# A change to a kernel

A Trainium2 kernel in raw Bass. Each change is traced through the code before it is run; then its result is given, and at the end why.

## The inputs

From the reference program:

~~~python
D_MODEL = 1024
BATCH = 1
SEQ = 512
DEPTH = 2
HEAD_DIM = 64
D_MIX = D_MODEL
N_HEADS_FOX = D_MIX // (2 * HEAD_DIM)
N_HEADS_DIL = D_MIX // (2 * HEAD_DIM)
D_FOX = N_HEADS_FOX * HEAD_DIM
D_DIL = N_HEADS_DIL * HEAD_DIM
N_IN = 4 * D_FOX + N_HEADS_FOX + 4 * D_DIL
PLE_DIM = 256
ROPE_THETA = 500000.0
ROPE_DIM = HEAD_DIM // 4
DILATED_PATTERNS = ((128, 1), (512, 4), (2048, 16))
BLOCK = 128
EPS = 1e-6
NEG = -1e30
FORGET_BIAS_INIT = 3.0
CHUNK = 64
N_MEM = 256
D_MIX_2 = D_MODEL
D_A = D_MIX_2 // 2
D_B = D_MIX_2 - D_A
HGRN_KDIM = 128
HGRN_HEADS = D_A // HGRN_KDIM
HGRN_VDIM = D_A // HGRN_HEADS
POOL_WINDOWS = (2, 4, 8, 16)
POOL_GROUPS = len(POOL_WINDOWS)
POOL_CH = D_B // POOL_GROUPS
D_IN = 4 * D_A + D_B
D_FF = ((8 * D_MODEL // 3) + 127) // 128 * 128
XA_HEADS = 4
XA_HEAD_DIM = D_MODEL // XA_HEADS
_drawn_inputs = setup_inputs
def setup_inputs(seed=0):
    out = dict(first_inputs(seed))
    for name, value in second_inputs(seed + 1).items():
        if name != "x":
            out[name + "_2"] = value
    return out
def setup_inputs(seed=0):
    import zlib
    import numpy as np
    out = dict(_drawn_inputs(seed))
    spreads = {}
    factors = {'b_f': 40.952,
     'qk_norm_g': 3.672,
     'ple_norm_g': 3.472,
     'xa_norm_2': 5.451,
     'mem_norm_2': 3.752}
    for name, (base, spread) in spreads.items():
        noise = np.random.default_rng([zlib.crc32(name.encode()), seed]).standard_normal(out[name].shape)
        drawn = base * np.exp(spread * noise) if base else spread * noise
        out[name] = __import__('jax').numpy.asarray(drawn.astype(out[name].dtype))
    for name, factor in factors.items():
        out[name] = (out[name] * factor).astype(out[name].dtype)
    return out
~~~

## The kernel

This version passes the check below. Parts that the changes do not touch are left out, as marked.

~~~python
from contextlib import ExitStack
import numpy as np
import concourse.bass as bass
from concourse import mybir
F32 = mybir.dt.float32
F32R = mybir.dt.float32r
I32 = mybir.dt.int32
U8 = mybir.dt.uint8
ALU = mybir.AluOpType
ACT = mybir.ActivationFunctionType
AX = mybir.AxisListType
P = 128
DEPTH = 2
SEQ = 512
NT = SEQ // P
D = 1024
KD = D // P
# ... lines 18 to 37 left out
NCHUNK = DFF // 256
# ... lines 39 to 42 left out
def constants():
# ... lines 44 to 57 left out
    first = np.concatenate([ident, fox.reshape(P, -1), dil.reshape(P, -1), upto.reshape(P, -1), inv], 1)
# ... lines 59 to 69 left out
    after = (s > t).astype(np.float32)
# ... lines 71 to 83 left out
        self.sem, self.base = sem, base
    def at(self, n):
        return self.sem, self.base + n
# ... lines 87 to 119 left out
    def gpsimd(self, pool):
        pass
# ... lines 122 to 127 left out
class Weights:
# ... lines 129 to 163 left out
    def split_hi(self, act, g):
        if g >= BLOCKS or g < self.hi_next:
            return
        assert g == self.hi_next, g
        self.hi_next += 1
        act.wait_ge(*self.loaded[g % 2].at(16 * (g // 2 + g % 2)))
        if g >= 2:
            act.wait_ge(*self.used.at(g - 1))
        act.activation(self.hi[g % 2][:], self.raw[g % 2][:], ACT.Copy).then_inc(self.hi_done.sem, 1)
    def split_lo(self, dve, g):
        if g >= BLOCKS or g < self.lo_next:
            return
        assert g == self.lo_next, g
        self.lo_next += 1
        dve.wait_ge(*self.hi_done.at(g + 1))
        dve.tensor_tensor(self.lo[g % 2][:], self.raw[g % 2][:], self.hi[g % 2][:], ALU.subtract).then_inc(self.lo_done.sem, 1)
# ... lines 180 to 190 left out
def tokens_block(pe, w, g, u, half, outs, nt=NT, ready=None, before=None):
    w.ready(pe, g)
    order = [(j, t) for j in range(4) for t in range(nt)] if ready else [(j, t) for t in range(nt) for j in range(4)]
    for j, t in order:
# ... lines 195 to 199 left out
        last = split_products(pe, outs(t), [x[:, k, t * P:(t + 1) * P] for x in u], w.part(g, j * 512, 512), k == 0, k == KD - 1)
    last.then_inc(w.used.sem, 1)
def features_block(pe, w, g, u, outs, ready=None, chunk_done=None, hooks={}):
    w.ready(pe, g)
    for f, k in [(f, k) for k in range(KD) for f in range(2)] if ready else [(f, k) for f in range(2) for k in range(KD)]:
        if ready and f == 0:
            ready(pe, k)
        last = split_products(pe, outs(f), w.part(g, k * 256 + f * P, P), [x[:, k, :] for x in u], k == 0, k == KD - 1)
        if chunk_done and f == 0 and k == KD - 1:
            last.then_inc(chunk_done.sem, 1)
        if (f, k) in hooks:
            hooks[f, k](pe)
    last.then_inc(w.used.sem, 1)
class Feed:
    def __init__(self, sig, k, u=None, gain=None, opening=False):
# ... lines 215 to 217 left out
        self.squared, self.summed = sig("x_squared", KD), sig("x_summed", KD - 1)
    def split_hi(self, act, c):
        act.wait_ge(*self.x.at(c + 1))
        act.activation(self.u[0][:, c, :], self.k.XT[:, c, :], ACT.Copy, scale=self.gain(c)).then_inc(self.hi.sem, 1)
    def square(self, act, c):
        act.wait_ge(*self.x.at(c + 1))
        if c >= 3 and self.u:
            act.wait_ge(*self.summed.at(c - 2))
        to = self.square_of(c)
        act.activation(to[:], self.k.XT[:, c, :], ACT.Square).then_inc(self.squared.sem, 1)
    def square_of(self, c):
        if c == 0:
            return self.k.total
        return self.k.sq[c % 2] if self.u else self.k.squares[c - 1]
    def split_lo(self, dve, c):
        dve.wait_ge(*self.hi.at(c + 1))
        dve.scalar_tensor_tensor(self.u[1][:, c, :], self.k.XT[:, c, :], self.gain(c), self.u[0][:, c, :],
                                 ALU.mult, ALU.subtract).then_inc(self.lo.sem, 1)
    def total(self, dve, c):
        if c == 0:
            return
        dve.wait_ge(*self.squared.at(c + 1))
        if c >= 2:
            dve.wait_ge(*self.summed.at(c - 1))
        dve.tensor_tensor(self.k.total[:], self.k.total[:], self.square_of(c)[:], ALU.add).then_inc(self.summed.sem, 1)
    def ready(self, pe, k):
        pe.wait_ge(*self.lo.at(k + 1))
class RowNorm:
    def __init__(self, sig, k, feed, bank=7, along=True):
        self.k, self.feed, self.bank = k, feed, bank
        self.summed, self.mean_ready, self.root_ready, self.ready = (
            sig(f"rows_{n}", 1) for n in ("summed", "mean", "root", "ready"))
        self.turned, self.row_ready = (sig(f"rows_{n}", 1 if along else 0) for n in ("turned", "row"))
    def sums(self, pe):
        k = self.k
        pe.wait_ge(*self.feed.summed.at(KD - 1))
        for t in range(NT):
            i = pe.matmul(k.PS[:, self.bank, t:t + 1], k.total[:, t * P:(t + 1) * P], k.ones[:, 0:1], start=True, stop=True)
        i.then_inc(self.summed.sem, 1)
    def mean(self, dve):
        k = self.k
        dve.wait_ge(*self.summed.at(1))
        dve.tensor_scalar(k.sums[:], k.PS[:, self.bank, 0:NT], 1.0 / D, EPS, ALU.mult, ALU.add)
        dve.drain()
        dve.reciprocal(k.rt[:], k.sums[:]).then_inc(self.mean_ready.sem, 1)
    def root(self, act):
        act.wait_ge(*self.mean_ready.at(1))
        act.activation(self.k.rt[:], self.k.rt[:], ACT.Sqrt).then_inc(self.root_ready.sem, 1)
    def refine(self, dve):
        k = self.k
        dve.wait_ge(*self.root_ready.at(1))
        refine(dve, k.sums[:], k.rt[:], k.scratch[:])
        dve.drain()
        dve.tensor_scalar(k.nrt[:], k.rt[:], -1.0, None, ALU.mult).then_inc(self.ready.sem, 1)
    def turn(self, pe):
        k = self.k
        pe.wait_ge(*self.ready.at(1))
        for t in range(NT):
            i = pe.transpose(k.PS[:, self.bank, t * P:(t + 1) * P], k.rt[:, t:t + 1].to_broadcast([P, P]), k.ident)
        i.then_inc(self.turned.sem, 1)
    def row(self, act):
        act.wait_ge(*self.turned.at(1))
        act.activation(self.k.R[:], self.k.PS[:, self.bank, :], ACT.Copy).then_inc(self.row_ready.sem, 1)
class Opening(Stage):
    def __init__(self, sig, k, m, feed, ins):
        self.k, self.m, self.feed, self.ins = k, m, feed, ins
# ... lines 284 to 288 left out
    def sync(self, sp):
        k, m, ins = self.k, self.m, self.ins
        sp.dma_start(k.gains1[:], ins["gains1"]).then_inc(self.gains_arrived.sem, 16)
        for c in range(4):
            k.w.load_piece(sp, c)
            sp.dma_start(k.XT[:, c, :], ins["xT"][:, c, :]).then_inc(self.x_arrived[c].sem, 16)
        for c in range(4, KD):
            sp.dma_start(k.XT[:, c, :], ins["xT"][:, c, :]).then_inc(self.x_arrived[c].sem, 16)
        k.w.load_upto(sp, 2)
        sp.dma_start(k.gains2[:], ins["gains2"]).then_inc(self.small.sem, 16)
        sp.dma_start(k.final_gain[:], ins["final"]).then_inc(self.small.sem, 16)
# ... lines 300 to 307 left out
    def scalar(self, act):
        k, m, feed = self.k, self.m, self.feed
        for c in range(KD):
# ... lines 311 to 315 left out
            act.activation(feed.u[0][:, c, :], k.XT[:, c, :], ACT.Copy, scale=feed.gain(c)).then_inc(feed.hi.sem, 1)
        k.w.split_hi(act, 1)
        for c in range(KD):
            if c >= 3:
                act.wait_ge(*feed.summed.at(c - 2))
            to = k.sq[c % 2] if c else k.total
            act.activation(to[:], k.XT[:, c, :], ACT.Square).then_inc(feed.squared.sem, 1)
        act.wait_ge(*self.small.at(16 * 6))
        act.activation(m.fa_both[:, :, 0:NH], m.fa_raw[:], ACT.Copy).then_inc(self.fa_hi.sem, 1)
    def vector(self, dve):
        k, m, feed = self.k, self.m, self.feed
        dve.memset(k.ones[:], 1.0)
# ... lines 328 to 332 left out
        for c in range(KD):
            feed.total(dve, c)
        dve.wait_ge(*self.fa_hi.at(1))
        dve.tensor_tensor(m.fa_both[:, :, NH:2 * NH], m.fa_raw[:], m.fa_both[:, :, 0:NH], ALU.subtract).then_inc(self.fa_lo.sem, 1)
class Angles(Stage):
# ... lines 338 to 344 left out
    def vector(self, dve):
# ... lines 346 to 354 left out
        dve.tensor_scalar(m.turns[:], m.ang[:], float(1 / (2 * np.pi)), 12582912.0, ALU.mult, ALU.add)
# ... lines 356 to 358 left out
        for c in (C1, C2, C3):
            dve.scalar_tensor_tensor(m.ang[:], m.turns[:], -float(c), m.ang[:], ALU.mult, ALU.add)
            dve.drain()
        dve.tensor_scalar(m.red[:], m.ang[:], float(np.pi / 2), None, ALU.add)
# ... lines 363 to 365 left out
        dve.tensor_tensor(m.red[:], m.red[:], m.over[:], ALU.add)
# ... lines 367 to 369 left out
class Residual(Stage):
    def __init__(self, sig, k, g0, u, feed, ready, aside=None):
        self.k, self.g0, self.u, self.feed, self.u_ready, self.aside = k, g0, u, feed, ready, aside
        self.first_done, self.turn, self.begun = sig("res_first", 3), None, 0
    def bank(self, c):
        return self.k.PS[:, 4 + c % 4, :]
    def begin(self, pe, c):
# ... lines 377 to 381 left out
        for f in range(2):
            i = split_products(pe, self.bank(f), self.k.w.part(self.g0, c * 256 + f * P, P), [x[:, c, :] for x in self.u],
# ... lines 384 to 386 left out
    def halves_block(self, pe):
        w, turn = self.k.w, self.turn
        def tile(c):
            for f in range(2):
                i = split_products(pe, self.bank(f), w.part(self.g0, c * 256 + f * P, P), [x[:, c, :] for x in self.u],
# ... lines 392 to 415 left out
    def vector(self, dve):
        k, feed = self.k, self.feed
        for b in range(4):
# ... lines 419 to 421 left out
            for c in (2 * b, 2 * b + 1):
# ... lines 423 to 426 left out
                dve.tensor_tensor(k.XT[:, c, :], self.bank(c), k.XT[:, c, :], ALU.add).then_inc(feed.x.sem, 1)
                feed.split_lo(dve, c)
                feed.total(dve, c)
    def tensor(self, pe):
# ... lines 431 to 435 left out
        for b in range(1 if started else 0, 4):
            if b >= 2:
                pe.wait_ge(*self.feed.x.at(2 * (b - 2) + 2))
            features_block(pe, self.k.w, self.g0 + b, self.u, lambda f: self.bank(2 * b + f),
                           ready=self.u_ready if b == 0 else None, chunk_done=self.first_done if b else None)
class TurnInTwo(Stage):
    BANKS = (6, 0, 1, 2, 0, 1, 2, 3)
    def __init__(self, sig, k, src, u, rec):
        self.k, self.src, self.u, self.rec = k, src, u, rec
        self.turned, self.hi, self.lo = sig("mix_turned", KD), sig("mix_hi", KD), sig("mix_lo", KD)
    def place(self, c):
        return (c + NT) % KD + 1
    def hi_of(self, act, c):
        act.wait_ge(*self.turned.at(self.place(c)))
        act.activation(self.u[0][:, c, :], self.k.PS[:, self.BANKS[c], :], ACT.Copy).then_inc(self.hi.sem, 1)
# ... lines 451 to 453 left out
    def turn(self, pe, t, c):
        i = pe.transpose(self.k.PS[:, self.BANKS[c], t * P:(t + 1) * P], self.src[:, t, c * P:(c + 1) * P], self.k.ident)
        if t == NT - 1:
            i.then_inc(self.turned.sem, 1)
# ... lines 458 to 473 left out
class Turn(Stage):
    BANKS = (0, 1, 2, 3, 0, 1, 2, 6)
    def __init__(self, sig, k, src, u, att):
        self.k, self.src, self.u, self.att = k, src, u, att
        self.turned, self.hi, self.lo = sig("mix_turned", KD), sig("mix_hi", KD), sig("mix_lo", KD)
    def hi_of(self, act, c):
        act.wait_ge(*self.turned.at(c + 1))
        act.activation(self.u[0][:, c, :], self.k.PS[:, self.BANKS[c], :], ACT.Copy).then_inc(self.hi.sem, 1)
# ... lines 482 to 484 left out
    def turn(self, pe, c):
        for t in range(NT):
            i = pe.transpose(self.k.PS[:, self.BANKS[c], t * P:(t + 1) * P], self.src[:, t, c * P:(c + 1) * P], self.k.ident)
        i.then_inc(self.turned.sem, 1)
# ... lines 489 to 505 left out
class HeadScores:
    def __init__(self, sig, k, m, mask):
        self.PS, self.m, self.mask = k.PS, m, mask
        self.scored, self.shifted, self.exped, self.turned = (
            sig(f"att_{n}", t) for n, t in (("scored", NH), ("shifted", NH), ("exped", NH * NT), ("turned", NH)))
        self.at = [k.PS[:, 1, 384:512], k.PS[:, 2, 0:256], k.PS[:, 1, 0:384], k.PS[:, 0, 0:512]]
# ... lines 512 to 518 left out
    def add_mask(self, dve, h):
        m = self.m
        dve.wait_ge(*self.scored.at(h + 1))
        if h >= 2:
            dve.wait_ge(*self.turned.at(h - 1))
        for t in range(NT):
            n = (t + 1) * P
            dve.tensor_tensor_reduce(out=m.S[h % 2][:, SOFF[t]:SOFF[t] + n], in0=self.at[t],
                                     in1=self.mask[:, SEQ - n:SEQ], scale=1.0, scalar=LOWEST, op0=ALU.add,
# ... lines 528 to 537 left out
class HeadsProjection(Stage):
    def __init__(self, sig, k, m, g0, u, layer, dilated, scores, opening, rows=None, u_ready=None, mixed=None, rows_free=None):
        self.k, self.m, self.g0, self.u, self.layer, self.dilated = k, m, g0, u, layer, dilated
        self.scores, self.opening, self.rows, self.u_ready, self.mixed, self.rows_free = scores, opening, rows, u_ready, mixed, rows_free
        self.z_out, self.sq_done, self.mean_ready = sig("heads_z_out", 2 * NT), sig("heads_sq_done", 2), sig("heads_mean_ready", 2)
        self.rstd_ready, self.normed, self.turned = sig("heads_rstd_ready", 2), sig("heads_normed", 2), sig("heads_turned", 2)
# ... lines 544 to 564 left out
    def gpsimd(self, pool):
        m = self.m
        pool.wait_ge(*self.rows_free[0].at(self.rows_free[1]))
        if not self.dilated:
            pool.memset(m.QT[HEAD:HEAD + 2, :, :], 1.0).then_inc(self.rows_set.sem, 1)
            pool.memset(m.KT[HEAD:HEAD + 2, :, :], 1.0).then_inc(self.rows_set.sem, 1)
        else:
            pool.memset(m.QT[HEAD:HEAD + 2, :, :], 0.0).then_inc(self.rows_set.sem, 1)
# ... lines 573 to 576 left out
    def scalar(self, act):
        k, m, w, g0 = self.k, self.m, self.k.w, self.g0
        def rows_of(bank, t):
            return k.PS[:, bank + t, :]
        def take(j):
            w.wait_used(act, g0 + 2 * j + 1)
            for t in range(NT):
                act.activation(m.zn[j][:, t * 512:(t + 1) * 512], rows_of(4 * j, t), ACT.Copy, scale=k.rt[:, t:t + 1])\
# ... lines 585 to 593 left out
        def even_heads(j):
            act.wait_ge(*self.turned.at(j + 1))
            dst, src = self.heads(j, 0)
            act.activation(dst, src, ACT.Copy, scale=self.SCALES[j]).then_inc(self.even_copied.sem, 1)
# ... lines 598 to 607 left out
        if not self.dilated:
            act.wait_ge(*self.fa_done.at(1))
            act.activation(m.fa_rows[:], k.PS[0:2 * NH, 7, :], ACT.Copy).then_inc(self.fa_row.sem, 1)
# ... lines 611 to 613 left out
            act.activation(m.fa_e[:], m.fa_e[:], ACT.Exp, scale=-1.0).then_inc(self.fa_exp.sem, 1)
# ... lines 615 to 618 left out
        if not self.dilated:
            act.wait_ge(*self.cum_done.at(1))
            act.activation(m.cum, k.PS[0:NH, 0, :], ACT.Copy).then_inc(self.cum_copied.sem, 1)
            act.activation(m.ncum[:], k.PS[0:NH, 0, :], ACT.Copy, scale=-1.0).then_inc(self.cum_copied.sem, 1)
# ... lines 623 to 630 left out
        for t in range(NT):
            act.activation(m.V[:, t, :], rows_of(4, t), ACT.Copy, scale=k.rt[:, t:t + 1]).then_inc(self.v_out.sem, 1)
# ... lines 633 to 638 left out
    def take_gates(self, act, t):
# ... lines 640 to 644 left out
        act.activation(self.m.G[:, t, :], k.PS[:, 4 + t, :], ACT.Silu, scale=k.rt[:, t:t + 1]).then_inc(self.g_out.sem, 1)
    def vector(self, dve):
        k, m, w, g0 = self.k, self.m, self.k.w, self.g0
        shape = [P, NT * NH, HEAD]
        def means(j):
            dve.wait_ge(*self.sq_done.at(j + 1))
            dve.tensor_reduce(m.sums[:], m.G[:].rearrange("p a (h d) -> p (a h) d", d=HEAD), AX.X, ALU.add)
            dve.drain()
            dve.tensor_scalar(m.sums[:], m.sums[:], 1.0 / HEAD, EPS, ALU.mult, ALU.add)
            dve.drain()
            dve.reciprocal(m.rstd[:], m.sums[:]).then_inc(self.mean_ready.sem, 1)
        def norm(j):
            n3 = m.zn[j][:].rearrange("p (a d) -> p a d", d=HEAD)
            dve.wait_ge(*self.rstd_ready.at(j + 1))
            refine(dve, m.sums[:], m.rstd[:], m.scratch[:])
# ... lines 660 to 665 left out
            if self.dilated:
# ... lines 667 to 676 left out
                dve.tensor_tensor(x2, m.rot[2][:], m.rot[3][:], ALU.add)
                dve.drain()
            dve.sem_inc(self.normed.sem, 1)
        def odd_heads(j):
            dve.wait_ge(*self.turned.at(j + 1))
# ... lines 682 to 690 left out
        if not self.dilated:
            dve.wait_ge(*self.fa_turned.at(1))
            for part in range(2):
                for t in range(NT):
                    y, a = m.fa_y[:, t * NH:(t + 1) * NH], (2 * t + part) * NH
                    i = dve.scalar_tensor_tensor(y, k.PS[:, 7, a:a + NH], k.rt[:, t:t + 1],
                                                 y if part else m.fa_bias[:, self.layer * NH:(self.layer + 1) * NH], ALU.mult, ALU.add)
# ... lines 698 to 724 left out
    def tensor(self, pe):
        k, m, w, g0, u = self.k, self.m, self.k.w, self.g0, self.u
        def turn(j):
# ... lines 728 to 732 left out
            i.then_inc(self.turned.sem, 1)
        def project(part, half, bank, before=None):
            tokens_block(pe, w, g0 + 2 * part + half, u, half, lambda t: k.PS[:, bank + t, :],
                         ready=self.u_ready if part == 0 else None, before=before)
        if self.rows:
            if g0 == 0:
                for j in range(4):
                    w.piece_ready(pe, j)
                    self.u_ready(pe, j)
                    for t in range(NT):
                        i = split_products(pe, k.PS[:, t, :], [x[:, j, t * P:(t + 1) * P] for x in u], w.part(0, j * 512, 512),
                                           j == 0, False)
# ... lines 745 to 751 stand in the diff
            pe.wait_ge(*self.rows.mean_ready.at(1))
            pe.wait_ge(*self.opening.fa_lo.at(1))
            for c in range(KD):
                both = m.fa_both[:, self.layer * KD + c, :]
                if c:
                    pe.matmul(k.PS[0:NH, 7, :], both[:, 0:NH], u[1][:, c, :], start=False, stop=False)
# ... lines 758 to 770 left out
            project(1, 0, 4, forget)
# ... lines 772 to 777 left out
            project(1, 1, 4)
            pe.wait_ge(*self.cum_copied.at(2))
        else:
            pe.wait_ge(*self.mixed[0].at(self.mixed[1]))
            project(1, 0, 4)
            project(1, 1, 4)
        turn(0)
        project(2, 0, 4, lambda pe, t: pe.wait_ge(*self.z_out.at(NT + t + 1)))
        project(2, 1, 4)
# ... lines 787 to 789 left out
        project(3, 0, 4, lambda pe, t: pe.wait_ge(*self.v_out.at(t + 1)))
# ... lines 791 to 801 left out
class HeadsAttention(Stage):
# ... lines 803 to 805 left out
    def scalar(self, act):
        m, turned = self.m, self.scores.turned
        for h in range(NH):
            act.wait_ge(*turned.at(h + 1))
            if h >= 2:
                act.wait_ge(*self.out_done.at(h - 1))
            act.activation(m.PT[h % 2][:, 0:512], self.k.PS[:, 3, :], ACT.Copy).then_inc(self.pt_act.sem, 1)
# ... lines 813 to 817 left out
    def vector(self, dve):
        m, PS, column = self.m, self.k.PS, self.column
# ... lines 820 to 830 left out
        for h in range(NH):
            if h + 1 < NH:
                self.scores.add_mask(dve, h + 1)
            dve.wait_ge(*self.scores.turned.at(h + 1))
# ... lines 835 to 846 left out
    def tensor(self, pe):
        m, PS = self.m, self.k.PS
        def turn(h):
# ... lines 850 to 858 left out
            i.then_inc(self.scores.turned.sem, 1)
# ... lines 860 to 897 left out
class PerLayer(Stage):
# ... lines 899 to 905 left out
    def split_hi(self, act):
        act.wait_ge(*self.arrived.at(16))
        act.activation(self.m.p_hi[:], self.m.p_raw[:], ACT.Copy).then_inc(self.hi.sem, 1)
    def split_lo(self, dve):
        dve.wait_ge(*self.hi.at(1))
        dve.tensor_tensor(self.m.p_lo[:], self.m.p_raw[:], self.m.p_hi[:], ALU.subtract).then_inc(self.lo.sem, 1)
    def sync(self, sp):
        self.k.w.load_upto(sp, self.g + 3)
    def scalar(self, act):
        m = self.m
        self.k.w.split_hi(act, self.g + 1)
        for pair in range(4):
# ... lines 918 to 922 left out
            act.activation(m.ple[:, 2 * pair:2 * pair + 2, :], self.k.PS[:, b:b + 2, :], ACT.Copy).then_inc(self.copied.sem, 1)
# ... lines 924 to 937 left out
class Gate(Stage):
    def __init__(self, sig, k, m, g0, u, feed, u_ready, rows):
        self.k, self.m, self.g0, self.u, self.feed, self.u_ready, self.rows = k, m, g0, u, feed, u_ready, rows
        self.first_done, self.scaled, self.sig_done = sig("res_first", 4), sig("gate_scaled", KD), sig("gate_sig", KD)
    def sync(self, sp):
        self.k.w.load_upto(sp, self.g0 + 6)
    def scalar(self, act):
        k = self.k
        self.rows.root(act)
        for b in range(4):
            k.w.split_hi(act, self.g0 + b + 1)
# ... lines 949 to 954 stand in the diff
                self.feed.square(act, c)
    def vector(self, dve):
        k, m, feed = self.k, self.m, self.feed
        self.rows.mean(dve)
        self.rows.refine(dve)
        for b in range(4):
            k.w.split_lo(dve, self.g0 + b + 1)
            if b == 0:
                dve.wait_ge(*self.rows.row_ready.at(1))
            for c in (2 * b, 2 * b + 1):
# ... lines 965 to 968 left out
                t = m.sig[c % 2]
                dve.tensor_tensor(t[:], k.PS[:, 4 + c % 4, :], k.R[:], ALU.mult).then_inc(self.scaled.sem, 1)
                if c:
                    feed.split_lo(dve, c - 1)
                    feed.total(dve, c - 1)
                dve.wait_ge(*self.sig_done.at(c + 1))
# ... lines 975 to 980 stand in the diff
        self.rows.sums(pe)
        self.u_ready(pe, KD - 1)
        for b in range(4):
            if b == 1:
                pe.wait_ge(*self.rows.row_ready.at(1))
            if b >= 2:
# ... lines 987 to 989 left out
class FeedForward(Stage):
    def __init__(self, sig, k, m, g0, u, u_ready, rows, feed, aside=None):
        self.k, self.m, self.g0, self.u, self.u_ready, self.rows, self.feed, self.aside = k, m, g0, u, u_ready, rows, feed, aside
# ... lines 993 to 1011 left out
    def scalar(self, act):
        k, m, w, feed = self.k, self.m, self.k.w, self.feed
# ... lines 1014 to 1016 left out
        def high(c):
            act.wait_ge(*self.gated.at(c + 1))
            act.activation(m.h_hi[c % 2][:], m.h[:], ACT.Copy).then_inc(self.h_hi.sem, 1)
# ... lines 1020 to 1022 left out
        self.rows.row(act)
# ... lines 1024 to 1049 left out
    def vector(self, dve):
        k, m, w, feed = self.k, self.m, self.k.w, self.feed
        R = k.R[:].unsqueeze(1).to_broadcast([P, 2, SEQ])
        def scale(c):
            w.wait_used(dve, self.up(c))
            dve.tensor_tensor(m.a[:], k.PS[:, 0:2, :], R, ALU.mult).then_inc(self.scaled.sem, 1)
        def weigh(c):
            dve.wait_ge(*self.silu.at(c + 1))
            dve.tensor_tensor(m.a[:], m.a[:], R, ALU.mult).then_inc(self.weighed.sem, 1)
# ... lines 1059 to 1065 left out
        def add(c, pair):
            if pair < 3:
                dve.wait_ge(*self.pair_done.at(3 * c + pair + 1))
            else:
                w.wait_used(dve, self.down(c))
            x = k.XT[:, 2 * pair:2 * pair + 2, :]
            b = 4 + 2 * (pair % 2)
            i = dve.scalar_tensor_tensor(x, k.PS[:, b:b + 2, :], 0.5, x, ALU.mult, ALU.add)
            if c < NCHUNK - 1:
                i.then_inc(self.added.sem, 1)
            else:
                i.then_inc(feed.x.sem, 2)
# ... lines 1078 to 1081 left out
        dve.wait_ge(*self.rows.row_ready.at(1))
        scale(0)
        weigh(0)
        for c in range(1, NCHUNK):
            if c == 1:
                gate(0)
            else:
                add(c - 2, 3)
# ... lines 1090 to 1092 left out
            scale(c)
# ... lines 1094 to 1099 left out
            add(c - 1, 0)
            add(c - 1, 1)
            low(c)
            add(c - 1, 2)
        add(NCHUNK - 2, 3)
        w.split_lo(dve, self.end)
        last = NCHUNK - 1
        if feed.u:
            add(last, 0)
            add(last, 1)
            feed.split_lo(dve, 0)
            feed.split_lo(dve, 1)
            add(last, 2)
            feed.split_lo(dve, 2)
            feed.split_lo(dve, 3)
            add(last, 3)
# ... lines 1116 to 1118 left out
            for c in range(KD):
                feed.total(dve, c)
        else:
            for pair in range(3):
                add(last, pair)
                if pair:
                    feed.total(dve, 2 * pair - 2)
                    feed.total(dve, 2 * pair - 1)
            for c in (KD - 2, KD - 1):
                if c == KD - 2:
                    dve.wait_ge(*self.last_first.at(1))
                else:
# ... lines 1131 to 1141 stand in the diff
            g = self.down(c)
            w.ready(pe, g)
            pe.wait_ge(*self.h_lo.at(c + 1))
            for pair in range(4):
                if c == NCHUNK - 1 and pair >= 2:
                    pe.wait_ge(*self.feed.x.at(2 * (pair - 1)))
# ... lines 1148 to 1157 left out
        features_block(pe, w, self.gate(0), self.u, lambda f: k.PS[:, 2 + f, :], hooks={(0, 3): self.rows.sums, (1, 2): self.rows.turn})
# ... lines 1159 to 1177 left out
class MixerProjection(Stage):
    def __init__(self, sig, k, m, g0, u, layer, u_ready, rows, ins, tables):
        self.k, self.m, self.g0, self.u, self.layer, self.u_ready, self.rows, self.ins, self.tables = (
            k, m, g0, u, layer, u_ready, rows, ins, tables)
# ... lines 1182 to 1199 left out
    def scalar(self, act):
        k, m, w, g0 = self.k, self.m, self.k.w, self.g0
        def each(out, bank, func, scale):
            for t in range(NT):
                i = act.activation(out[:, t, :], k.PS[:, bank + t, :], func, scale=scale[:, t:t + 1])
# ... lines 1205 to 1212 left out
        self.rows.row(act)
        w.split_hi(act, g0 + 3)
        w.wait_used(act, g0 + 1)
        for t in range(NT):
            act.activation(m.t1[:, t, :], k.PS[:, t, :], ACT.Abs, scale=k.rt[:, t:t + 1]).then_inc(self.zread.sem, 1)
        for t in range(NT):
            act.activation(m.K[:, t, :], k.PS[:, t, :], ACT.Sigmoid, scale=k.nrt[:, t:t + 1]).then_inc(self.zread.sem, 1)
        w.split_hi(act, g0 + 4)
        act.wait_ge(*self.zread.at(2 * NT))
        act.activation(m.t1[:], m.t1[:], ACT.Exp, scale=-1.0)
# ... lines 1223 to 1226 left out
        each(m.V, 4, ACT.Copy, k.rt).then_inc(self.vread.sem, 1)
# ... lines 1228 to 1230 left out
        act.activation(m.t2[:], m.t2[:], ACT.Exp, scale=-1.0)
# ... lines 1232 to 1236 left out
        each(m.U, 0, ACT.Copy, k.rt).then_inc(self.uread.sem, 1)
# ... lines 1238 to 1241 left out
        for g in range(4):
            act.wait_ge(*self.pooled.at(g + 1))
            act.activation(m.pT[:, g, :], k.PS[:, g, :], ACT.Copy).then_inc(self.pool_copied.sem, 1)
        w.split_hi(act, g0 + 10)
    def vector(self, dve):
        k, m, w, g0 = self.k, self.m, self.k.w, self.g0
# ... lines 1248 to 1262 left out
        dve.tensor_tensor(m.esum[:], e0, e1, ALU.add).then_inc(self.rsum.sem, 1)
# ... lines 1264 to 1276 left out
        dve.tensor_tensor(m.esum[:], e0, e1, ALU.add)
# ... lines 1278 to 1281 left out
        dve.tensor_scalar(m.lnlb[:], l1, on, floor, ALU.mult, ALU.add)
# ... lines 1283 to 1285 left out
        dve.tensor_scalar(m.one_less[:], m.one_less[:], 1.0, None, ALU.add)
# ... lines 1287 to 1291 left out
        rows = [a[:].unsqueeze(1).to_broadcast(full) for a in (m.ln1m, m.lnlb, m.one_less)]
        dve.tensor_tensor(m.t2[:], m.t2[:], rows[0], ALU.add)
# ... lines 1294 to 1301 left out
        dve.tensor_tensor(m.LF[:], m.LF[:], m.t2[:], ALU.add).then_inc(self.lf.sem, 1)
# ... lines 1303 to 1310 left out
        dve.tensor_tensor(m.Q[:], k.PS[:, 4:8, :], k.R[:].unsqueeze(1).to_broadcast(full), ALU.mult).then_inc(self.qread.sem, 1)
    def tensor(self, pe):
        k, m, w, g0 = self.k, self.m, self.k.w, self.g0
        def project(part, half, bank, ready=None, before=None):
            tokens_block(pe, w, g0 + 2 * part + half, self.u, half, lambda t: k.PS[:, bank + t, :], ready=ready, before=before)
        project(0, 0, 0, ready=self.u_ready)
        project(0, 1, 0, before=lambda pe, t: self.rows.sums(pe) if t == 1 else None)
        self.rows.turn(pe)
        project(1, 0, 4, before=lambda pe, t: pe.wait_ge(*self.rows.row_ready.at(1)) if t == 3 else None)
        project(1, 1, 4)
        pe.wait_ge(*self.zread.at(2 * NT))
        pe.wait_ge(*self.zmin.at(NT))
        project(2, 0, 0)
        project(2, 1, 0)
        pe.wait_ge(*self.vread.at(1))
        project(3, 0, 4)
        project(3, 1, 4)
# ... lines 1328 to 1339 left out
class PoolAndStates(Stage):
# ... lines 1341 to 1346 left out
    def scalar(self, act):
# ... lines 1348 to 1351 left out
        act.activation(uh[:, 0:NT, :], m.LF[:], ACT.Copy).then_inc(self.lf_hi.sem, 1)
        act.activation(uh[:, 6, 0:P], m.after, ACT.Copy)
        act.activation(uh[:, 4:6, :].rearrange("p a n -> p (a n)"), m.level, ACT.Copy).then_inc(self.lf_hi.sem, 1)
# ... lines 1355 to 1369 left out
    def take_states(self, dve):
# ... lines 1371 to 1374 left out
        for c in (1, 2):
            dve.drain()
            for h in range(HH):
                cols = slice(h * P, (h + 1) * P)
                d = (c - 1) * HH + h
                i = dve.scalar_tensor_tensor(m.St[:, c, cols], m.St[:, c - 1, cols], m.dec[:, d:d + 1],
                                             k.PS[:, 5 + c, cols], ALU.mult, ALU.add)
# ... lines 1382 to 1416 left out
class Recurrence(Stage):
    UNITS = 5
    def __init__(self, sig, k, m, states, u, tables):
# ... lines 1420 to 1422 left out
        self.kcopied, self.summed, self.exped = sig("rec_kcopied", HH), sig("rec_summed", NT * HH), sig("rec_exped", NT * HH)
# ... lines 1424 to 1430 left out
    def gpsimd(self, pool):
        m, right = self.m, self.right
        pool.wait_ge(*self.states.mapped_read.at(4))
        for i in range(2):
            pool.memset(m.AT[i][:], 0.0).then_inc(self.zeroed.sem, 1)
        for h in range(HH):
            pool.wait_ge(*self.kcopied.at(h + 1))
            pool.wait_ge(*self.exped.at(NT * (h + 1)))
            for n in range(LEVELS):
                e = right(m.E[(h + 1) % 2][:, n, :], n, 0)
                pool.tensor_tensor(e, e, right(m.Kf[h % 2][:], n, 0), ALU.mult).then_inc(self.keysweighed.sem, 1)
    def scalar(self, act):
        k, m = self.k, self.m
        def exps(h):
# ... lines 1445 to 1447 left out
            act.activation(m.Kf[h % 2][:], k.PS[:, 4, :], ACT.Copy).then_inc(self.kcopied.sem, 1)
            for c in range(NT):
                act.wait_ge(*self.summed.at(NT * h + c + 1))
# ... lines 1451 to 1468 left out
    def vector(self, dve):
# ... lines 1470 to 1498 left out
        def finish(h):
            dve.wait_ge(*self.outsq.at(h + 1))
            dve.tensor_reduce(m.osum[:, h * NT:(h + 1) * NT], m.mix[:, :, h * P:(h + 1) * P], AX.X, ALU.add)
# ... lines 1502 to 1517 left out
        dve.tensor_scalar(m.osum[:], m.osum[:], 1.0 / P, EPS, ALU.mult, ALU.add)
# ... lines 1519 to 1527 left out
    def tensor(self, pe):
# ... lines 1529 to 1539 left out
        def sums(h):
            for c in range(NT):
                if NT * h + c >= 2:
                    pe.wait_ge(*self.exped.at(NT * h + c - 1))
                for half in range(2):
                    for x in (uh, ul):
                        i = pe.matmul(k.PS[:, 2 * (c % 2) + half, :], x[:, c, h * P:(h + 1) * P],
                                      uh[:, 4 + half, :], start=x is uh, stop=x is ul)
                i.then_inc(self.summed.sem, 1)
# ... lines 1549 to 1585 left out
        sums(0)
# ... lines 1587 to 1590 left out
        sums(1)
        for h in range(HH):
# ... lines 1593 to 1599 left out
            if h + 2 < HH:
                sums(h + 2)
class CrossProjection(Stage):
    def __init__(self, sig, k, m, g0, u, u_ready, rows, first, gain, mem_in):
        self.k, self.m, self.g0, self.u, self.u_ready, self.rows, self.first, self.gain, self.mem_in = (
            k, m, g0, u, u_ready, rows, first, gain, mem_in)
        self.mem_arrived, self.mem_hi, self.mem_lo = sig("memory_arrived", 16), sig("memory_hi", KD), sig("memory_lo", KD)
        once = 1 if first else 0
# ... lines 1608 to 1617 left out
    def scalar(self, act):
        k, m, w, g0 = self.k, self.m, self.k.w, self.g0
        def take_q(b):
            w.wait_used(act, g0 + b)
            j = 2 * (b % 2)
            act.activation(m.qT[:, 2 * b:2 * b + 2, :], k.PS[:, j:j + 2, :], ACT.Copy, scale=XD ** -0.5).then_inc(self.q_copied.sem, 1)
# ... lines 1624 to 1630 left out
        if self.first:
            act.activation(m.mem_sq[:], m.mem_raw[:], ACT.Square).then_inc(self.mem_squared.sem, 1)
        for c in range(KD):
            act.activation(m.mem_hi[:, c, :], m.mem_raw[:, c, :], ACT.Copy, scale=self.gain(c)).then_inc(self.mem_hi.sem, 1)
        w.split_hi(act, g0 + 4)
        take_q(2)
        if self.first:
# ... lines 1638 to 1641 left out
        if self.first:
            act.wait_ge(*self.mem_turned.at(1))
            act.activation(k.mem_R[:], k.PS[:, 5, 0:NMEM], ACT.Copy).then_inc(self.mem_row.sem, 1)
        def take_v(n):
            w.wait_used(act, g0 + 9 + 2 * n)
            for t in range(MT):
                act.activation(m.Vm[:, t, n * 512:(n + 1) * 512], k.PS[:, 4 + 2 * n + t, :], ACT.Copy, scale=k.mem_rt[:, t:t + 1])\
# ... lines 1649 to 1657 left out
    def vector(self, dve):
        k, m, w, g0 = self.k, self.m, self.k.w, self.g0
# ... lines 1660 to 1664 left out
        if self.first:
            dve.wait_ge(*self.mem_squared.at(1))
            dve.tensor_reduce(m.mem_total[:], m.mem_sq[:].rearrange("p k n -> p n k"), AX.X, ALU.add).then_inc(self.mem_reduced.sem, 1)
# ... lines 1668 to 1672 left out
        if self.first:
            dve.wait_ge(*self.mem_summed.at(1))
            dve.tensor_scalar(m.mem_mean[:], k.PS[:, 6, 0:MT], 1.0 / D, EPS, ALU.mult, ALU.add)
# ... lines 1676 to 1680 left out
        if self.first:
# ... lines 1682 to 1695 left out
    def tensor(self, pe):
        k, m, w, g0 = self.k, self.m, self.k.w, self.g0
        um = (m.mem_hi, m.mem_lo)
        for b in range(4):
# ... lines 1700 to 1702 left out
            if b == 0:
                self.rows.sums(pe)
            if b == 2 and self.first:
                pe.wait_ge(*self.mem_reduced.at(1))
                for t in range(MT):
                    i = pe.matmul(k.PS[:, 6, t:t + 1], m.mem_total[:, t * P:(t + 1) * P], k.ones[:, 0:1], start=True, stop=True)
                i.then_inc(self.mem_summed.sem, 1)
        if self.first:
# ... lines 1711 to 1727 left out
class CrossAttention(Stage):
    BANKS = (4, 4, 0, 2)
    def __init__(self, sig, k, m, u, proj):
# ... lines 1731 to 1733 left out
        self.p, self.turned, self.ptact = sig("cross_p", XH), sig("att_turned", XH), sig("att_ptact", XH)
        self.ptdve, self.out, self.hi = sig("att_ptdve", XH), sig("att_out", 2 * XH), sig("mix_hi", 2 * XH)
        self.lo = sig("mix_lo", 2 * XH)
    def exps(self, act, h):
        k, m = self.k, self.m
        act.wait_ge(*self.max.at(h + 1))
        for t in range(NT):
            act.activation(m.Pm[h % 2][:, t, :], k.PS[:, 2 * (h % 2) + t // 2, (t % 2) * 256:(t % 2) * 256 + 256], ACT.Exp,
                           bias=m.xmax[h % 2][:, t:t + 1], scale=k.rt[:, t:t + 1],
                           accum_out=m.xsum[h % 2][:, t:t + 1]).then_inc(self.exped.sem, 1)
    def scalar(self, act):
        k, m = self.k, self.m
        for h in range(XH):
            act.wait_ge(*self.turned.at(h + 1))
            act.activation(m.PTm[h % 2][:, 0, :], k.PS[:, self.BANKS[h], :], ACT.Copy).then_inc(self.ptact.sem, 1)
            if h + 2 < XH:
                self.exps(act, h + 2)
            for f in range(2):
                act.wait_ge(*self.out.at(2 * h + f + 1))
                act.activation(self.u[0][:, 2 * h + f, :], k.PS[:, 6 + f, :], ACT.Copy).then_inc(self.hi.sem, 1)
# ... lines 1754 to 1767 left out
    def vector(self, dve):
        k, m = self.k, self.m
        for h in range(XH):
            dve.wait_ge(*self.turned.at(h + 1))
# ... lines 1772 to 1789 left out
    def tensor(self, pe):
        k, m = self.k, self.m
        pe.wait_ge(*self.proj.v_copied.at(2))
        for h in range(XH):
# ... lines 1794 to 1800 left out
            i.then_inc(self.turned.sem, 1)
# ... lines 1802 to 1813 left out
                if h:
                    pe.wait_ge(*self.lo.at(2 * h - 1 + f))
                for j in range(MT):
                    a = h * XD + f * P
                    i = pe.matmul(k.PS[:, 6 + f, :], m.Vm[:, j, a:a + P], m.PTm[h % 2][:, j, :], start=j == 0, stop=j == 1)
                i.then_inc(self.out.sem, 1)
# ... lines 1820 to 1863 stand in the diff
    m.mask_fox, m.mask_dil = m.table[:, 0:SEQ], m.table[:, SEQ:2 * SEQ]
    m.upto, m.inv_freq = m.table[:, 2 * SEQ:3 * SEQ], m.table[:, 3 * SEQ:]
    m.qk_gain = mem.put("qk_gain", [P, DEPTH * 4 * HEAD])
    m.cos, m.sin = mem.put("cos", [P, NT, HALF]), mem.put("sin", [P, NT, HALF])
    m.fa_raw = mem.put("fa_raw", [P, DEPTH * KD, NH])
    m.fa_both = mem.put("fa_both", [P, DEPTH * KD, 2 * NH], F32R)
    m.fa_bias = mem.put("fa_bias", [P, DEPTH * NH])
    m.fa_y, m.fa_e, m.lf = (mem.put(n, [P, NT * NH]) for n in ("fa_y", "fa_e", "lf"))
    m.sums, m.rstd, m.scratch = (mem.put(n, [P, NT * NH]) for n in ("sums1", "rstd1", "scratch1"))
# ... lines 1873 to 1879 left out
    at = mem.top
# ... lines 1881 to 1891 left out
    m.S = [mem.put(f"S{i}", [P, 1280]) for i in range(2)]
# ... lines 1893 to 1901 left out
    m.sig = [mem.put(f"sig{i}", [P, SEQ]) for i in range(2)]
# ... lines 1903 to 1908 left out
    m.level, m.after = m.table[:, 0:(LEVELS + 1) * P], m.table[:, (LEVELS + 1) * P:]
# ... lines 1910 to 1960 left out
def two_models(nc, ins, out):
    mem, k = Memory(nc), Box()
    k.PS = nc.alloc_psum_tensor("PS", [P, 8, 512], F32)
    ident = mem.put("ident", [P, P])
    k.ident = ident[:, :]
    k.ones = mem.put("ones", [P, 1])
    k.rt, k.nrt, k.sums, k.scratch = (mem.put(n, [P, NT]) for n in ("rt", "nrt", "sums", "scratch"))
    k.mem_rt = mem.put("mem_rt", [P, MT])
    k.gains1, k.gains2 = mem.put("gains1", [P, DEPTH * 2 * KD]), mem.put("gains2", [P, DEPTH * 5 * KD])
    k.final_gain, k.flag = mem.put("final_gain", [P, KD]), mem.put("flag", [P, DEPTH * 2])
    mem.top = (mem.top + 2047) // 2048 * 2048
    k.XT = mem.put("XT", [P, KD, SEQ])
# ... lines 1973 to 1977 left out
    k.R = mem.put("R", [P, SEQ])
    rows_at = mem.top
    k.total = mem.put("total", [P, SEQ])
# ... lines 1981 to 1993 left out
    with ExitStack() as ctx:
        sig = Signals(nc, ctx)
        k.w = Weights(sig, raw, hi, lo, ins["weights"])
        stages = []
        feed = Feed(sig, k, k.UA, gain1(0, 0), opening=True)
        opening = Opening(sig, k, m1, feed, ins)
        stages.append(opening)
        free_rows = (opening.tables, 32)
        for layer in range(DEPTH):
            g0 = layer * NB1
            scores = HeadScores(sig, k, m1, m1.mask_fox)
            rows = RowNorm(sig, k, feed, along=False)
            proj = HeadsProjection(sig, k, m1, g0, k.UA, layer, False, scores, opening, rows, feed.ready, rows_free=free_rows)
            fox = HeadsAttention(sig, k, m1, scores, 0, proj)
            stages += [proj, fox]
# ... lines 2009 to 2018 left out
            rows = RowNorm(sig, k, feed)
# ... lines 2020 to 2022 left out
            stages += [proj, dil, turn, out1, ple, gate]
# ... lines 2024 to 2026 left out
        for layer in range(DEPTH):
            g0 = DEPTH * NB1 + layer * NB2
            rows, u_ready = RowNorm(sig, k, feed), feed.ready
            feed = Feed(sig, k, k.UA, gain2(layer, 1))
            stages.append(FeedForward(sig, k, m2, g0, u, u_ready, rows, feed, None if layer else tables))
            rows = RowNorm(sig, k, feed)
# ... lines 2033 to 2038 left out
            stages += [proj, states, rec, out2.turn, out2]
            rows = RowNorm(sig, k, feed, along=False)
            cross = CrossProjection(sig, k, m2, g0 + 47, k.UB, feed.ready, rows, layer == 0, gain2(layer, 3), ins["mem"])
            attend = CrossAttention(sig, k, m2, k.UA, cross)
            feed = Feed(sig, k, k.UB, gain2(layer, 4))
            attend.follower = Residual(sig, k, g0 + 59, k.UA, feed, attend.ready)
            stages += [cross, attend, attend.follower]
            rows, u_ready = RowNorm(sig, k, feed), feed.ready
            feed = Feed(sig, k, k.UB, gain2(layer + 1, 0)) if layer + 1 < DEPTH else Feed(sig, k)
            stages.append(FeedForward(sig, k, m2, g0 + 63, k.UB, u_ready, rows, feed))
            u = k.UB
        stages.append(Closing(sig, k, RowNorm(sig, k, feed), feed, out))
        with nc.Block(no_gpsimd_drain=True) as block:
            @block.sync
            def _(sp):
                for s in stages:
                    s.sync(sp)
            @block.scalar
            def _(act):
                for s in stages:
                    s.scalar(act)
            @block.vector
            def _(dve):
                for s in stages:
                    s.vector(dve)
            @block.tensor
            def _(pe):
                for s in stages:
                    s.tensor(pe)
            @block.gpsimd
            def _(pool):
                for s in stages:
# ... lines 2071 to 2134 left out
~~~

## The check

Each version is built for the chip and then run in the instruction-level simulator with its race detector on. The run must end, and the outputs must be finite and agree with the reference within bounds. A version can fail by a data race, a semaphore race, a deadlock, NaN or inf, wrong values, a read of memory that it has not written, or a refusal by the build. The simulator fills memory that was never written with NaN and refuses most reads of bytes that still belong to an earlier tile.

## Change 1, to the kernel above

~~~diff
--- before.py
+++ after.py
@@ -745,7 +745,7 @@
                 i.then_inc(w.used.sem, 1)
             else:
                 project(0, 0, 0)
-            project(0, 1, 0, lambda pe, t: self.rows.sums(pe) if t == 1 else None)
+            project(0, 1, 0, lambda pe, t: self.rows.sums(pe) if t == (1 if g0 else 3) else None)
         else:
             project(0, 1, 0)
         if not self.dilated:
@@ -949,6 +949,8 @@
             if b == 0:
                 self.rows.row(act)
             for c in (2 * b, 2 * b + 1):
+                if c == KD - 1:
+                    k.w.split_hi(act, self.g0 + 5)
                 act.wait_ge(*self.scaled.at(c + 1))
                 act.activation(self.m.sig[c % 2][:], self.m.sig[c % 2][:], ACT.Sigmoid).then_inc(self.sig_done.sem, 1)
                 self.feed.split_hi(act, c)
@@ -975,6 +977,7 @@
                 dve.tensor_tensor(t[:], t[:], m.ple[:, c, :], ALU.mult)
                 dve.drain()
                 dve.tensor_tensor(k.XT[:, c, :], t[:], k.XT[:, c, :], ALU.add).then_inc(feed.x.sem, 1)
+        k.w.split_lo(dve, self.g0 + 5)
         feed.split_lo(dve, KD - 1)
         feed.total(dve, KD - 1)
     def tensor(self, pe):
@@ -1131,11 +1134,8 @@
                     w.wait_used(dve, self.down(last))
                 x = k.XT[:, c, :]
                 dve.scalar_tensor_tensor(x, k.PS[:, 4 + c % 4, :], 0.5, x, ALU.mult, ALU.add).then_inc(feed.x.sem, 1)
-                if c == KD - 2:
-                    feed.total(dve, 4)
-                    feed.total(dve, 5)
-            feed.total(dve, KD - 2)
-            feed.total(dve, KD - 1)
+            feed.total(dve, KD - 4)
+            feed.total(dve, KD - 3)
     def tensor(self, pe):
         k, m, w = self.k, self.m, self.k.w
         def down(c):
@@ -1820,44 +1820,37 @@
     def ready(self, pe, c):
         pe.wait_ge(*self.lo.at(c + 1))
 class Closing(Stage):
-    OWN = 6
     def __init__(self, sig, k, rows, feed, out):
         self.k, self.rows, self.feed, self.out = k, rows, feed, out
-        self.done, self.gained = sig("final_done", self.OWN), sig("final_gained", KD - self.OWN)
-        self.pool_done, self.stored = sig("final_pool_done", KD - self.OWN), sig("final_stored", 16 * KD)
-    def store(self, sp, c):
-        sp.dma_start(self.out[c * P:(c + 1) * P, :], self.k.XT[:, c, :]).then_inc(self.stored.sem, 16)
+        self.done, self.stored = sig("final_done", KD), sig("final_stored", 16 * KD)
     def sync(self, sp):
-        for c in range(self.OWN):
+        for c in range(KD):
             sp.wait_ge(*self.done.at(c + 1))
-            self.store(sp, c)
-            if c in (3, 5):
-                p = c // 4
-                sp.wait_ge(*self.pool_done.at(p + 1))
-                self.store(sp, self.OWN + p)
+            sp.dma_start(self.out[c * P:(c + 1) * P, :], self.k.XT[:, c, :]).then_inc(self.stored.sem, 16)
         sp.wait_ge(*self.stored.at(16 * KD))
     def scalar(self, act):
-        k = self.k
-        for c in range(self.OWN, KD):
-            act.activation(k.XT[:, c, :], k.XT[:, c, :], ACT.Copy, scale=k.final_gain[:, c:c + 1]).then_inc(self.gained.sem, 1)
         self.rows.root(act)
-        self.rows.row(act)
     def vector(self, dve):
         k = self.k
         self.rows.mean(dve)
         self.rows.refine(dve)
-        dve.wait_ge(*self.rows.row_ready.at(1))
-        for c in range(self.OWN):
-            dve.scalar_tensor_tensor(k.XT[:, c, :], k.XT[:, c, :], k.final_gain[:, c:c + 1], k.R[:], ALU.mult, ALU.mult)               .then_inc(self.done.sem, 1)
+        dve.wait_ge(*self.rows.turned.at(1))
+        for c in range(KD):
+            dve.scalar_tensor_tensor(k.XT[:, c, :], k.XT[:, c, :], k.final_gain[:, c:c + 1], k.PS[:, self.rows.bank, :],
+                                     ALU.mult, ALU.mult).then_inc(self.done.sem, 1)
     def tensor(self, pe):
-        self.rows.sums(pe)
+        k, feed = self.k, self.feed
+        def add(source, first, last):
+            for t in range(NT):
+                i = pe.matmul(k.PS[:, self.rows.bank, t:t + 1], source[:, t * P:(t + 1) * P], k.ones[:, 0:1], start=first, stop=last)
+            return i
+        pe.wait_ge(*feed.squared.at(KD - 1))
+        add(feed.square_of(KD - 2), True, False)
+        pe.wait_ge(*feed.summed.at(KD - 3))
+        add(k.total, False, False)
+        pe.wait_ge(*feed.squared.at(KD))
+        add(feed.square_of(KD - 1), False, True).then_inc(self.rows.summed.sem, 1)
         self.rows.turn(pe)
-    def gpsimd(self, pool):
-        k = self.k
-        pool.wait_ge(*self.gained.at(KD - self.OWN))
-        pool.wait_ge(*self.rows.row_ready.at(1))
-        for c in range(self.OWN, KD):
-            pool.tensor_tensor(k.XT[:, c, :], k.XT[:, c, :], k.R[:], ALU.mult).then_inc(self.pool_done.sem, 1)
 def first_memory(mem, k, big):
     m = Box()
     m.table = mem.put("table1", [P, 3 * SEQ + HALF])
~~~

### Trace

**Step 1. The hunks in order.**
- HeadsProjection: `rows.sums` on bank 7 moves from t == 1 to t == 3 when g0 == 0.
- Gate.scalar: `split_hi(self.g0 + 5)` is added before chunk 7's `scaled` wait. It touches weight slot (g0+5)%2, `used` and `hi_done`.
- Gate.vector: `split_lo(self.g0 + 5)` is added after the chunk loop.
- FeedForward.vector, branch without `feed.u`: totals now end at chunk 5, and totals 6 and 7 go.
- Closing: the GpSimd share, `row`, `gained` and `pool_done` go. All eight chunks are done on VectorE from PSUM bank 7. TensorE sums three sources (`squares` of chunk 6, `total`, `squares` of chunk 7) into bank 7, columns 0 to 3.

**Step 2. Later sums in layer 0.** Does anything depend on t == 1? `tokens_block` without `ready` runs t = 0..3 with j inside; the line that calls `before` is left out. The t == 3 call still happens in the same block, before `pe.wait_ge(*self.rows.mean_ready.at(1))`. `sums` waits for `summed.at(KD - 1)`, which Opening.vector produces without needing this block's end. The output blocks use banks 0 to 3, and the sums use bank 7. That wait closes it.

**Step 3. Early weight split on ScalarE.** Can `split_hi(g0+5)` block? It waits for `used.at(g0+4)`, which is blocks up to g0+3 finished. Gate's own blocks are g0..g0+3, and the last one's end signals `used`. For b = 3 the printed parts of the tensor loop show no need of chunk 7's sigmoid; lines 987 to 989 are left out. Chunk 7's `scaled` needs block 3's output anyway. The load is asked for by `load_upto(sp, self.g0 + 6)`. Slot (g0+5)%2 in `raw` was last g0+3's, split low at b = 2. A repeat by the next stage returns at `g < self.hi_next`. No block is found.

**Step 4. The matching low split.** VectorE waits for `hi_done.at(g0+6)`. ScalarE issued that split before it waited for `scaled.at(8)`, and VectorE incremented `scaled` to 8 inside the loop, before this point. ScalarE's progress there needs nothing after the low split. The low slot's earlier reader is block g0+3, and `hi_done` for g0+5 follows `used.at(g0+4)`. The slot is free.

**Step 5. Totals in the last FeedForward.** The feed has u = None, so `square_of(c)` is `k.total` for c = 0 and `k.squares[c - 1]` otherwise. Pair 1 gives totals 0 and 1; pair 2 gives 2 and 3. After the loop `total(4)` and `total(5)` run. `total(0)` increments nothing, so `summed` ends at 5 = KD − 3, which is what Closing waits for. Squares 6 and 7 sit in `squares[5]` and `squares[6]`, which have their own buffers, so the three sources cover chunks 0 to 7 once each. As arithmetic on the inputs it adds up. Whether Signals checks for unused counts (`row_ready`, `summed`) is not printed.

**Step 6. Who still uses bank 7 when Closing begins?** `RowNorm(sig, k, feed)` takes the default bank=7. FeedForward's last chunks are read by
`dve.scalar_tensor_tensor(x, k.PS[:, 4 + c % 4, :], 0.5, x, ALU.mult, ALU.add).then_inc(feed.x.sem, 1)`.
For c = 6 that reads bank 6; for c = 7 it reads bank 7, all 512 columns. The counts of `feed.x` are 2, 4, 6 after the three pairs, 7 after c = 6, and 8 only after bank 7 has been read.

The removed `sums` waited for `summed.at(7)`. That came from `total(7)`, which waited for `squared.at(8)`, which waited for `x.at(8)`. Bank 7's read was therefore finished before TensorE wrote it.

The new code begins with `pe.wait_ge(*feed.squared.at(KD - 1))`, which is 7. The seventh square is chunk 6, and `square` waits for `x.at(c + 1)` = 7. So the chain behind the first new matmul is: VectorE c = 6 done, ScalarE square of chunk 6 done. VectorE's c = 7 instruction is not in it.

Could another wait order it? The `w.wait_used(dve, self.down(last))` before c = 7 orders TensorE's earlier matmuls before the read, not the read before later matmuls. The wait for `summed.at(5)` stands after the first `add`; besides, totals 4 and 5 are issued behind c = 7, but the first four matmuls are already issued by then. `squared.at(8)` would cover it, and it comes later still.

So `add(feed.square_of(KD - 2), True, False)` writes `PS[:, 7, 0:4]` while VectorE may still be reading `PS[:, 7, :]` for chunk 7. By the cycle table the VectorE PSUM read costs about (120+512)/0.96 = 658 ns and the ScalarE square about (224+512)/1.2 = 613 ns, both startable once c = 6 is done, so an overlap is within reach. The Trainium skill's PSUM page calls a TensorE write against a VectorE read of the same bank and quadrant a collision that the hardware does not arbitrate. This is an unordered pair in both bytes and bank.

**Step 7. The accumulation flags.** Three sources are added, with the t loop inside each. The first `add` issues start=True at columns 0, 1, 2, 3 of one bank. The skill's PSUM page says that a first matmul clears the written bits of the whole 2 KiB bank on the quadrants it writes. After t = 3 only column 3 has its bit set. Then `add(k.total, False, False)` overwrites columns 0, 1 and 2 and adds on column 3. The third `add` accumulates on all four.

Tokens 0 to 383 therefore lack chunk 6's squares: about an eighth of the mean square is missing, and the inverse root is roughly 7 % too large. On the chip that is finite and wrong on every schedule.

**Step 8. The rest of Closing.** `wait_ge(*self.rows.turned.at(1))` covers VectorE's read of bank 7. The new operand is a single PSUM tensor input with fp32 SBUF output, which is legal. `mean` reads bank 7 after `summed.at(1)`, and `turn` waits for `ready`, which follows it. Writes to `k.XT` come after `squared.at(8)` through the sums chain. Stores wait for `done.at(c + 1)` with c = 0..7, and 16 × 8 = 128 is the final count. No deadlock is found.

**Step 9. Weighing.** Two faults stand. The written-bit fault gives wrong numbers by the PSUM page. The bank 7 fault exists at the first new matmul: no chain of semaphores joins VectorE's chunk 7 read to it, whichever timing is taken, so a detector that follows ordering should report it during the run, before outputs are compared. The forecast is a data race on PSUM bank 7, with wrong values as the next candidate.

Verdict before the run: it fails with a data race (chance of passing: 3 in 100).

### Result

The version failed with a data race.

~~~text
PsumBankConflict: PSUM bank conflict (core 0): PE WRITE(PS) and the earlier DVE READ(PS) both use PSUM bank 7, partitions 0-31, and nothing orders them: the earlier instruction is DVE instruction #1864 and engine PE is only synchronized with DVE instructions through #1863.
Prior Instruction I-6661 : DVE TensorScalarPtr wait:S[w_used]>=242 out=[dt.float32@XT_60_set+3584:[[4096, 128], [1, 512]]] in=[dt.float32@PS_set+3584:[[4096, 128], [1, 512]], 0.5, dt.float32@XT_60_set+3584:[[4096, 128], [1, 512]]] op0=AluOpType.mult reverse0=False op1=AluOpType.add reverse1=False apply_transpose=False is_tensor_scalar_addr=False is_scalar_tensor_tensor=True is_tensor_tensor_scan=False negate_second_output=False  update:S[x_done]++1
Current Instruction I-21351 :  PE Matmult wait:S[x_squared]>=103 out=[dt.float32@PS_set+3584:[[4096, 128], [1, 1]]] in=[dt.float32@ones_50_set:[[1, 128], [1, 1]], dt.float32@square6_189_set:[[512, 128], [1, 128]]] start_tensor_calc=True stop_tensor_calc=False tile_size=(128, 128) tile_position=(0, 0) 
~~~

## Trying a fix

Step 6 holds: DVE #1864 reads bank 7 (`PS_set+3584`), while the PE matmul, waiting only for `x_squared>=103`, follows #1863. Bank 4, whose reads end by `x.at(6)`, keeps the early sums. Step 7 holds too: only the first matmul there may start.

~~~diff
--- before.py
+++ after.py
@@ -1843,5 +1843,6 @@
         def add(source, first, last):
             for t in range(NT):
-                i = pe.matmul(k.PS[:, self.rows.bank, t:t + 1], source[:, t * P:(t + 1) * P], k.ones[:, 0:1], start=first, stop=last)
+                i = pe.matmul(k.PS[:, self.rows.bank, t:t + 1], source[:, t * P:(t + 1) * P], k.ones[:, 0:1],
+                              start=first and t == 0, stop=last)
             return i
         pe.wait_ge(*feed.squared.at(KD - 1))
@@ -2041,5 +2042,5 @@
             stages.append(FeedForward(sig, k, m2, g0 + 63, k.UB, u_ready, rows, feed))
             u = k.UB
-        stages.append(Closing(sig, k, RowNorm(sig, k, feed), feed, out))
+        stages.append(Closing(sig, k, RowNorm(sig, k, feed, bank=4), feed, out))
         with nc.Block(no_gpsimd_drain=True) as block:
             @block.sync
~~~

`squared.at(7)` implies `x.at(7)`, so bank 4's last read, by pair 2, is finished. Sums, transposes and final reads all follow `rows.bank`. One start clears the bank's bits on all four quadrants; columns 1 to 3 are then overwritten once and accumulated twice. No count changes. The risks are a simulator objection to columns opened without their own start, and a fault in Closing that the race hid. Both look small, so a pass is expected. Chance of passing: 88 in 100.

The patched version stopped with an error in the simulator.

~~~text
RuntimeError: I-21362: start=False matmul into PS outside an open accumulation group in that PSUM bank (none started, already stopped, or the data belongs to another group): missing start=True?
~~~

### A second try, on top of the first

The run no longer reports the bank 7 race, and one start survives the first source, but the first patch fell short at the other end of the group. The message refuses I-21362, a `start=False` matmul outside an open group in its PSUM bank. The third `add` keeps `stop=last` on every column: its t = 0 matmul closes the one group that bank 4 holds, and t = 1 to 3 then add with `start=False` to a closed group. The number likely names its t = 1 matmul: counting from I-21351 as the first, and giving each of the two waits between the calls a number, makes t = 0 I-21361. The repair has to stop the group once, on the last matmul, t = NT - 1 of the third source.

~~~diff
--- before.py
+++ after.py
@@ -1844,5 +1844,5 @@
             for t in range(NT):
                 i = pe.matmul(k.PS[:, self.rows.bank, t:t + 1], source[:, t * P:(t + 1) * P], k.ones[:, 0:1],
-                              start=first and t == 0, stop=last)
+                              start=first and t == 0, stop=last and t == NT - 1)
             return i
         pe.wait_ge(*feed.squared.at(KD - 1))
~~~

Twelve matmuls now form one group: started by the first, stopped by the twelfth, which also carries the `summed` increment that `mean` waits for. No column is read before it closes. Written bits are handled as before, so each column gets three sources. The remaining risks are that the simulator tracks stops by column and objects at the read, or that a fault after the sums still hides. The message's bank wording speaks against the first. Chance of passing: 88 in 100.

The patched version passed the check.

The run confirms that bank 4 is ordered and that the twelve matmuls are accepted as one group; the patched version was not run on a chip. The patch cures the race and the repeated start without an added wait, and gives up no part of the change. Waiting for `feed.x.at(KD)` with bank 7 kept would also have ordered the pair, but would have put the first sums behind chunk 7's add. The other hunks passed only together.

## Why change 1 failed

By the Trainium skill's PSUM page, two engines' uses of one bank and quadrant must be ordered. The passing kernel reads bank 7 for chunk 7 too. There `rows.sums` waited for `summed.at(7)`, which came from `total(7)`, `squared.at(8)` and `x.at(8)`, hence after that read.

The same page gives the second rule: a start clears the written bits of the whole bank on the quadrants written, so when columns there accumulate in interleaved passes, a later column's start must not come between an earlier column's matmuls. The second run adds the simulator's counterpart, as the message puts it: a `start=False` matmul needs an open group in its bank, so here the group may stop only on its last matmul. On the chip a stop has no observable effect, by that page. The repeated start would lose sums there.

A chip can be harmed by the race as well. The hardware does not arbitrate the collision, and reads can return wrong data. Columns 0 to 3 could also be overwritten before chunk 7 is added. How often the timing meets was not run.

The trace in hindsight. The forecast was right. Step 6 decided it, with the same bank, pair and missing link as the message.

One clause in step 6 is false: "both startable once c = 6 is done". Chunk 7's add also waits for `w.wait_used(dve, self.down(last))`, shown as `w_used>=242`. The missing order does not depend on this.

Step 7's fault is real by the PSUM page, but no run compared outputs with it in place. Only column 3 keeps chunk 6's squares, and sqrt(8/7) is about 1.07. The step weighed the start flags and passed over the stop flags, which the simulator refused once the start was mended. The patched version starts once and stops once.

Step 2 applies the wrong loop order. The block `project(0, 1, 0, ...)` has part 0, so `project` passes `ready=self.u_ready`, and `tokens_block` then runs j outside and t inside. The block still reaches t == 3 before the wait for `mean_ready`, so the conclusion stands.

Steps 2 and 3 leaned partly on left-out lines. The patched version keeps the moved sums, early splits and shortened totals, which settles those doubts for the simulator.

To carry over. When a reduction on TensorE is started at an earlier semaphore count, check that the waits still cover the last use, read or write, of the same PSUM bank and quadrants by another engine. When several columns of one bank and the same quadrants accumulate in interleaved passes through start flags, check that only the first matmul issued for them has `start` set. For the simulator, check also that no `stop` comes before the last of them.
